# A change to a kernel

A Trainium2 kernel in Tile. Each change is traced through the code before it is run; then its result is given, and at the end why.

## The inputs

From the reference program:

~~~python
D_MODEL = 1024
BATCH = 1
SEQ = 512
DEPTH = 2
DEC_BATCH = 1
DEC_SEQ = 32
PAST_LEN = 128
CHUNK = 64
N_MEM = 256
BRANCH = 2 * D_MODEL
MIX_W = 3 * D_MODEL // 2
MEM_W = D_MODEL // 2
MEM_HEADS = 4
MEM_HD = MEM_W // MEM_HEADS
RW_HD = 64
RW_HEADS = MIX_W // RW_HD
LORA = 64
RW_PROJ = 3 * MIX_W + 2 * LORA
RW_IN = RW_PROJ + MEM_W + BRANCH
DF_HD = 64
DF_HEADS = MIX_W // (2 * DF_HD)
DF_VD = 2 * DF_HD
DF_IN = 3 * MIX_W + MEM_W + BRANCH
Q_BLOCK = 128
N_RWKV = (DEPTH + 1) // 2
N_DIFF = DEPTH // 2
EPS = 1e-6
GN_EPS = 64e-5
NEG_INF = -1e30
kernel_name = 'hybrid_rwkv7_diffattn_stream_step'
~~~

The reference program's inputs, by name, type and shape:

~~~text
x_prompt: float32 [1, 512, 1024]
mem_prompt: float32 [1, 256, 1024]
x_sample: float32 [1, 32, 1024]
state_rwkv: float32 [1, 1, 24, 64, 64]
state_shift: float32 [1, 1, 4736]
cache_k: float32 [1, 1, 128, 12, 128]
cache_v: float32 [1, 1, 128, 12, 128]
cache_mem_k: float32 [2, 1, 256, 4, 128]
cache_mem_v: float32 [2, 1, 256, 4, 128]
norm_w: float32 [2, 1024]
mem_norm_w: float32 [2, 1024]
w_mem_k: float32 [2, 1024, 512]
w_mem_v: float32 [2, 1024, 512]
w_out: float32 [2, 2048, 1024]
final_norm_w: float32 [1024]
rw_in: float32 [1, 1024, 7296]
rw_mu: float32 [1, 4736]
rw_w0: float32 [1, 1536]
rw_w_up: float32 [1, 64, 1536]
rw_a0: float32 [1, 1536]
rw_a_up: float32 [1, 64, 1536]
rw_k_k: float32 [1, 1536]
rw_k_a: float32 [1, 1536]
rw_r_k: float32 [1, 24, 64]
rw_ln_w: float32 [1, 1536]
rw_ln_b: float32 [1, 1536]
df_in: float32 [1, 1024, 7168]
df_lq1: float32 [1, 64]
df_lk1: float32 [1, 64]
df_lq2: float32 [1, 64]
df_lk2: float32 [1, 64]
df_subln: float32 [1, 128]
~~~

## The kernel

This version passes the check below. Parts that the changes do not touch are left out, as marked.

~~~python
import math
from contextlib import ExitStack
from itertools import chain, islice
import concourse.bass as bass
import concourse.tile as tile
from concourse import mybir
from concourse.masks import make_identity
F32 = mybir.dt.float32
F32R = mybir.dt.float32r
BF16 = mybir.dt.bfloat16
I32 = mybir.dt.int32
AF = mybir.ActivationFunctionType
ALU = mybir.AluOpType
AX = mybir.AxisListType
P = 128
D = 1024
KT = D // P
TP = 512
TS = 32
T = TP + TS
TH = T // 2
NS = 16
MIXW = 1536
NPAIR = MIXW // P
NMEM = 256
MH = 4
# ... lines 27 to 31 left out
QB, KB = 2, 1
# ... lines 33 to 35 left out
SGB = 2
HNB = 3
NGATED = 4
MADE = 6
# ... lines 40 to 80 left out
OUT_ORDER = [0, 1, 2, 3, 4, 5, 6, 7, 8, 9, 10, 12, 13, 14, 15, 11]
# ... lines 82 to 87 left out
ZW = 9 * P
# ... lines 89 to 94 left out
class Trunk:
    def __init__(self, ctx, tc, a, outs):
        self.ctx, self.tc, self.nc, self.a, self.o = ctx, tc, tc.nc, a, outs
    def pool(self, name, bufs, space=None, ctx=None, side=None):
        kw = {"reuse_waits": "tile", "side": side} if space is None else {"space": space}
        return (ctx or self.ctx).enter_context(self.tc.tile_pool(name=name, bufs=bufs, **kw))
    def order(self, later, first):
# ... lines 102 to 124 left out
        for src, n in rows:
# ... lines 126 to 128 left out
    def columns(self, par, name, pool=None, tag="m"):
        src, n = par
        out = self.c.tile([P, n], F32, name=name)
        ps = (pool or self.psm).tile([P, 512], F32, tag=tag, name="ps_par")
# ... lines 133 to 159 left out
    def consts_rwkv(self, c):
# ... lines 161 to 182 left out
        for c0, n, base in ((0, 4, 0), (4, 1, -2)):
            nc.gpsimd.iota(t4[:, c0 : c0 + n], pattern=[[-4, n], [-1, 2], [0, 64]], base=base, channel_multiplier=1,
# ... lines 185 to 199 left out
        for at, w in ((64, 1.0), (96, -2.0), (98, 1.0), (100, 1.0)):
            cl2 = c.tile([NCL * NBLK, 1], F32, name=f"cl{at}")
            self.ve.tensor_scalar(cl2[:], cl[:], float(at), None, ALU.is_ge)
# ... lines 203 to 212 left out
        self.nlam = self.c.tile([P, 1], F32, name="nlam")
# ... lines 214 to 218 left out
        nc.gpsimd.memset(self.q20[:], 1.0)
        nc.gpsimd.memset(self.uz[:].bitcast(F32), 0.0)
        nc.gpsimd.memset(self.rr[:].bitcast(F32), 0.0)
    def pads(self, t):
        for c0 in (1024 + 32, 1024 + 96):
            self.nc.gpsimd.memset(t[:, c0 : c0 + 32], 0.0)
    def load(self, src, c0):
        h = KT // 2
# ... lines 227 to 233 stand in the diff
        if self.made:
            return self.made.pop(0)
        w, todo = self.split(self.early.pop(0) if self.early else self.load(src, c0))
        for fn, _ in todo:
            fn()
# ... lines 239 to 247 stand in the diff
    def split(self, raw):
        hi = self.wp.tile([P, KT, P], F32R, tag="whi", name="whi", bufs=2)
        lo = self.wp.tile([P, KT, P], F32R, tag="wlo", name="wlo", bufs=2)
        todo = []
        for q in range(2):
            k = slice(q * KT // 2, (q + 1) * KT // 2)
            todo.append((lambda k=k, q=q: self.ae.copy(hi[:, k], raw[q][:]), 0.0))
            todo.append((lambda k=k, q=q: self.ve.tensor_tensor(lo[:, k], raw[q][:], hi[:, k].bitcast(F32), ALU.subtract),
                         LATER))
        return (hi, lo), todo
    def put_off(self, fn, us=0.0):
        self.later.append((fn, us))
        return fn
    def until(self, fn):
        while any(f is fn for f, _ in self.later):
            self.later.pop(0)[0]()
    def some(self, room):
# ... lines 265 to 267 left out
        if self.later and 0 < self.later[0][1] <= room and self.place_no > self.acted + 1:
            fn, us = self.later.pop(0)
            fn()
        if self.later and self.later[0][1] == 0:
            self.later.pop(0)[0]()
            self.acted = self.place_no
        return us
    def gemm(self, blocks, xs, evac, cols=T, parts=2):
        nc = self.nc
        h = cols // parts
        n = len(blocks)
        for s in range(parts):
            ps = self.psg.tile([P, 512], F32, tag="g", name="ps_g")
            out = ps[:, :h]
            v = slice(s * h, s * h + h)
            for b, ((hi, lo), (xh, xl)) in enumerate(zip(blocks, xs)):
                for k in range(KT):
                    self.te.matmul(out, hi[:, k, :], xh[:, k, v], start=(b == 0 and k == 0), stop=False)
                    self.te.matmul(out, hi[:, k, :], xl[:, k, v], start=False, stop=False)
                    self.te.matmul(out, lo[:, k, :], xh[:, k, v], start=False, stop=(b == n - 1 and k == KT - 1))
            evac(out, v)
    def proj(self, src, c0, evac):
        self.gemm([self.weights(src, c0)], [(self.hh, self.hl)], evac)
        self.used()
    def steps(self, w, evac):
        for v in (slice(0, TH), slice(TH, T)):
            if len(self.open) > 1:
                self.until(self.open.pop(0))
            ps = self.psg.tile([P, 512], F32, tag="g", name="ps_g")
            for k in range(KT):
                for t, x in ((0, self.hh), (0, self.hl), (1, self.hh)):
                    self.te.matmul(ps[:, :TH], w[t][:, k, :], x[:, k, v], start=k == 0 and x is self.hh and t == 0,
                                             stop=k == KT - 1 and t == 1)
                    if k == KT - 1 and t == 1:
                        self.open.append(evac(ps[:, :TH], v))
# ... lines 303 to 306 left out
    def inputs(self):
        a, w36, w12 = self.a, NPROJ - 1, 12
        w = a["rw_in"][0]
        self.ordered = True
        with ExitStack() as ctx:
# ... lines 312 to 322 left out
            def keys(*ks):
# ... lines 324 to 347 left out
            self.ident = self.c.tile([P, P], F32, name="ident")
# ... lines 349 to 360 left out
            rb, hs = two[:, :NMEM], two[:, NMEM : 2 * NMEM].rearrange("p (k t) -> p k t", k=KT)
            pk = [self.psg.tile([P, 512], F32, tag="g", name="ps_g") for _ in range(3)]
            pk.append(self.psx.tile([P, 512], F32, tag="x", name="ps_x"))
# ... lines 364 to 366 left out
            src, out = self.mem_source(0, 0)
# ... lines 368 to 378 left out
            def key(k):
# ... lines 380 to 400 left out
            def turned(k):
                ps = ps_t[k] = self.psc.tile([P, 512], F32, tag="c", name="ps_t")
                for i in range(4):
                    self.te.transpose(ps[:, i * P : i * P + P], xp[i][:, k * P : k * P + P], self.ident[:])
# ... lines 405 to 495 left out
    def shifted(self, j, tag, bufs, w=None):
        p = self.rp
        raw = self.raw0[0]
        self.raw0.reverse()
        made = {}
        def evac(ps, v):
# ... lines 502 to 505 left out
        def tail():
            self.ae.copy(self.shc[:, :, j : j + 1], raw[:, TP : T + 1 : TS].unsqueeze(2))
            made["out"] = p.tile([P, T], F32, tag=tag, name=tag, bufs=bufs)
# ... lines 509 to 548 left out
    def rw_prep(self, st, rkv):
# ... lines 550 to 577 left out
        def turned(q, s, dst, bias):
            h = slice(s * TH, s * TH + TH)
            ps = self.psm.tile([P, 512], F32, tag="m", name="ps_wa")
            self.te.matmul(ps[:, :TH], uh[:, q, :], self.lora[q][:, h], start=True, stop=False)
            self.te.matmul(ps[:, :TH], uz[:, q, :], self.lora[q][:, h], start=False, stop=True)
            self.ae.activation(dst[:, h], ps[:, :TH], AF.Tanh, bias=col(bias), scale=0.5)
# ... lines 584 to 635 left out
        for q, c0, n in ((0, 0, TP), (1, TP, TS)):
# ... lines 637 to 683 left out
        ps = [self.psm.tile([P, 512], F32, tag="m", name="ps_ats") for _ in range(2)]
# ... lines 685 to 709 left out
        ps = self.psm.tile([P, 512], F32, tag="m", name="ps_bts")
# ... lines 711 to 765 left out
    def rw_at(self, st):
        at, ats, sc2 = st["at"], st["ats"], st["sc2"]
# ... lines 768 to 775 left out
    def rw_merge(self, st):
        at, p = st["at"], self.rb2
# ... lines 778 to 785 left out
        ps = self.psx.tile([P, 512], F32, tag="x", name="ps_w1")
# ... lines 787 to 793 left out
        ps = self.psx.tile([P, 512], F32, tag="x", name="ps_w2")
# ... lines 795 to 800 left out
    def place(self, st, c):
        at, ats, sv, bt = (st[n] for n in ("at", "ats", "sv", "bt"))
        e = c % 2
        zs, ro = (self.H[1], self.H[0]) if e == 0 else (self.H[0], self.H[1])
        A = [at[:, e, f, c // 2] if c < 8 else ats[:, f] for f in (1 - e, e)]
        return e, zs, ro, A, sv[c // 4][:, c % 4, :], bt[c // 4][:, c % 4, :]
    def rw_values(self, st):
        avz, H = self.avz, self.H
        for sets in (((0, 8),), ((1, 3, 5, 7), (2, 4, 6))):
            yield
            ps = [self.psm.tile([P, 4, P], F32, tag="m", name=f"ps_v{cs[0]}") for cs in sets]
            for j in range(len(sets[0])):
                for h in range(2):
                    for q, cs in zip(ps, sets):
                        if j < len(cs):
                            _, zs, ro, A, cv, _ = self.place(st, cs[j])
# ... lines 817 to 821 left out
    def outputs(self, st, cs, ps, i):
        for h in range(2):
            for c in cs:
                _, _, ro, A, cv, _ = self.place(st, c)
# ... lines 826 to 831 left out
        ps = self.psc.tile([P, 4, P], F32, tag="c", name="ps_c")
# ... lines 833 to 865 left out
    def rw_sample(self, st):
# ... lines 867 to 871 left out
        ps = self.psm.tile([P, 4, P], F32, tag="m", name="ps_si")
        self.te.transpose(ps[:, 0, :], sl[:], self.ident[:])
# ... lines 874 to 881 left out
        ps = self.psx.tile([P, 4, P], F32, tag="x", name="ps_yc")
# ... lines 883 to 887 left out
    def lam_in(self):
        t = self.lamt = self.rk0.tile([P, 10, 64], F32, tag="gsq", name="lam", bufs=1)
        for j, n in enumerate(("df_lq1", "df_lk1", "df_lq2", "df_lk2")):
            self.se.dma_start(t[:, j, :], self.a[n].to_broadcast([P, 64]))
    def lam_out(self):
# ... lines 893 to 896 left out
        self.ve.scalar_tensor_tensor(self.nlam[:], ls[:, 1:2], -LAM_INIT, ls[:, 0:1], ALU.add, ALU.subtract)
    def shift_out(self):
        ps = self.psm.tile([P, 512], F32, tag="m", name="ps_sh")
        so = self.ma.tile([2 * NPROJ, P], F32, name="sho")
        self.te.transpose(ps[: 2 * NPROJ, :P], self.shc[:].rearrange("p q j -> p (q j)"), self.ident[:])
        self.ae.copy(so[:], ps[: 2 * NPROJ, :P])
        for q, n in ((0, 3), (1, 9)):
            self.se.dma_start(self.o[n][0, 0].rearrange("(j p) -> j p", p=P), so[q * NPROJ : q * NPROJ + NPROJ, :])
    def state_out(self, S, dst):
        nc, p = self.nc, self.rk0
        ps = self.psm.tile([P, 4, P], F32, tag="m", name="ps_so")
        self.te.transpose(ps[:, 0, :], S[:], self.ident[:])
        so = p.tile([P, 64], F32, tag="so", name="so", bufs=1)
        for h in range(2):
# ... lines 911 to 919 stand in the diff
            if not self.ordered:
                return gated()
            done.append(self.put_off(gated, 0.43))
            return gated
        done = []
        def get():
            self.until(done[-1])
            return sg
        return sg, get, evac
    def gate(self, src, c0):
        self.gates += 1
        sg, _, evac = self.gate_evac(self.gates)
        self.proj(src, c0, evac)
        return sg
    def dest(self, g, sg):
        return self.o1[g] if self.o1 else sg
    def put(self, g, t):
        self.out.add(g)
        if not self.o1:
            self.se.dma_start(self.oscr[g // 8][:, g % 8, :], t[:])
    def rw_finish(self, st):
# ... lines 941 to 959 left out
        for q, c0, n in ((0, 0, TP), (1, TP, TS)):
            ps = (self.psm if q else self.psx).tile([P, 512], F32, tag="m" if q else "x", name="ps_y")
            if q == 0:
                for i in range(4):
                    self.te.transpose(ps[:, i * P : i * P + P], yt[:, i, :], self.ident[:])
            else:
                self.te.transpose(ps[:, :P], yt[:, 4, :], self.ident[:])
            self.ve.scalar_tensor_tensor(bv[:, c0 : c0 + n], ps[:, :n], self.lnw[:, pr : pr + 1], bv[:, c0 : c0 + n],
                                         ALU.mult, ALU.add)
        yield
        sg = st["gate"]()
        self.ve.scalar_tensor_tensor(sg[:], sg[:], 0.5, bv[:], ALU.mult, ALU.mult)
        self.put(pr, sg)
    def mem_tiles(self):
        return [self.mp.tile([P, KT, NMEM], F32R, name=n) for n in ("mmh", "mml")]
    def mem_split(self, i, k, mo, mh, ml):
        for j, t in enumerate(mo, k):
# ... lines 977 to 1004 left out
        ps = ps_pool.tile([P, 512], F32, tag=ps_tag, name="ps_mkt")
# ... lines 1006 to 1023 left out
    def mem_kv(self, i, mh, ml, kind, ps_pool, ps_tag):
        src, out = self.mem_source(i, kind)
# ... lines 1026 to 1035 left out
    def mem_block(self, i, kind, h, mh, ml, w, out, ps_pool, ps_tag):
# ... lines 1037 to 1039 left out
        ps = self.psg.tile([P, 512], F32, tag="g", name="ps_g")
        for k in range(KT):
            for u, x in ((0, mh), (0, ml), (1, mh)):
                end = k == KT - 1 and u == 1
# ... lines 1044 to 1050 left out
    def softmax(self, ps, n, p, pt=None):
# ... lines 1052 to 1063 left out
    def query_evac(self, p, bufs=1):
        q = p.tile([P, T], F32, tag="mq", name="mq", bufs=bufs)
        return q, lambda ps, v: self.ae.mul(q[:, v], ps, P ** -0.5)
    def mem_steps(self, st, i, h, p, two):
# ... lines 1068 to 1071 left out
        def values():
            mv = p.tile([P, 2, P], F32, tag="mhv", name="mhv", bufs=two)
            cv = p.tile([P, 2, P], F32, tag="cmv", name="cmv", bufs=two)
            self.se.dma_start(mv[:], self.mem[i, 1][h][:].rearrange("p (j c) -> p j c", j=2))
            self.se.dma_start(cv[:], a["cache_mem_v"][i, 0, :, h, :].rearrange("(j p) d -> p j d", p=P))
            return mv, cv
        self.se.dma_start(ct[:], a["cache_mem_k"][i, 0, :, h, :].rearrange("(j p) d -> p j d", p=P))
        self.se.dma_start(mk[:], self.mem[i, 0][h][:])
        if two > 1:
            mv, cv = values()
        yield
        ck = p.tile([P, NMEM], F32, tag="cmk", name="cmk")
        ps = self.psm.tile([P, 512], F32, tag="m", name="ps_ck")
        for j in range(2):
            self.te.transpose(ps[:, j * P : j * P + P], ct[:, j, :], self.ident[:])
        self.ae.copy(ck[:], ps[:, :NMEM])
        groups, made = ((0, 1), (2, 3), (4,)), []
        def scores(tiles):
            ps = self.psm.tile([P, 512], F32, tag="m", name="ps_mm")
            for u, t in enumerate(tiles):
# ... lines 1092 to 1098 left out
            pt = p.tile([P, 2, NMEM], F32, tag="mp", name="mp", bufs=2)
# ... lines 1100 to 1102 left out
            made.append((tiles, pt, rs))
        def weighted():
            tiles, pt, rs = made[-1]
# ... lines 1106 to 1108 left out
        def turned(tiles, pt, _):
            k = len(tiles)
            ps = self.psm.tile([P, 512], F32, tag="m", name="ps_mt2")
            for j in range(2):
                for u in range(k):
                    c = (j * k + u) * P
                    self.te.transpose(ps[:, c : c + P], pt[:, u, j * P : j * P + P], self.ident[:])
            c, d = tiles[0] * P, P - TS if tiles[0] == 4 else 0
            self.ae.copy(pT[:, :, c : c + k * P - d], ps[:, : 2 * k * P].rearrange("p (j c) -> p j c", j=2)[:, :, d:])
# ... lines 1118 to 1123 left out
        if two == 1:
            mv, cv = values()
        pT = p.tile([P, 2, T], F32, tag="mpT", name="mpT")
        turned(*made[0])
        yield
        scores(groups[2])
        yield
        weighted()
        yield
        turned(*made[1])
        yield
        turned(*made[2])
# ... lines 1136 to 1144 stand in the diff
        self.put(12 + h, g)
    def fetch(self, p, g):
        hi = p.tile([P, T], F32R, name=f"hi{g}")
        if self.o1:
            op, tag = self.lows.get(g, (p, f"lo{g}"))
            return hi, op.tile([P, T], F32R, tag=tag, name=f"lo{g}"), self.o1[g][:]
        lo = p.tile([P, T], F32R, name=f"lo{g}")
        t = lo[:].bitcast(F32)
        self.se.dma_start(t, self.oscr[g // 8][:, g % 8, :])
        return hi, lo, t
    def gated(self, g, hi, lo, t):
        self.ae.copy(hi[:], t)
        (self.nc.gpsimd if g % 2 and self.o1 else self.ve).tensor_tensor(lo[:], t, hi[:].bitcast(F32), ALU.subtract)
        return hi, lo
    def put_split(self, tiles):
        hi, lo, t = tiles
        self.put_off(lambda: self.ae.copy(hi[:], t))
        self.last_split = self.put_off(lambda: self.ve.tensor_tensor(lo[:], t, hi[:].bitcast(F32), ALU.subtract), LATER)
    def w_out_blocks(self, i):
        w = self.a["w_out"][i]
        todo = [(0, 0), (1, 0), (0, 1), (1, 1)] + [(k, q) for k in range(2, KT) for q in range(2)]
        return [(w[q * D : (q + 1) * D, :], k * P) for k, q in todo]
    def w_out(self, i, p, order, consume, extra=None, o=None):
        came, o = [], o or {}
        left = [g for g in order if g not in o]
        def fetch(n=1):
            while left and len(came) < n and (self.o1 or left[0] in self.out):
                g = left.pop(0)
                came.append((g, self.fetch(p, g)))
        def ahead(n):
            for _ in range(n):
                fetch()
                if came:
                    g, t = came.pop(0)
                    o[g] = self.gated(g, *t)
                    fetch(depth)
        depth = 4 if self.o1 else NGATED
        fetch(depth)
        half = [[g for g in order if g // 8 == q] for q in range(2)]
        units = [(k, q, half[q][4 * j : 4 * j + 4], j == 1) for q in range(2) for j in range(2) for k in range(2)]
        units += [(k, q, half[q], True) for k in range(2, KT) for q in range(2)]
        ws, ps = {}, {}
        halves = [slice(0, TH), slice(TH, T)]
        def products():
            for k, q, gs, last in units:
                if (k, q) not in ws:
                    ws[k, q] = self.weights(None, 0)
                hi, lo = ws[k, q]
                ahead(len([g for g in gs if g not in o]))
                if q == 0 and k not in ps:
                    pool, tag = (self.psc, "c") if k == 1 else (self.psg, "g")
                    ps[k] = [pool.tile([P, 512], F32, tag=tag, name="ps_g") for _ in range(2)]
                end = q == 1 and last
                for vs in [halves] if k < 2 else [[v] for v in halves]:
                    for j, g in enumerate(gs):
                        if k < 2 and (j + k) % 2 == 0:
                            ahead(1)
                        if end and extra is not None and j == len(gs) // 2:
                            extra(k, vs)
                        for v in vs:
                            out = ps[k][v.start // TH][:, :TH]
                            wh, wl = hi[:, g % 8, :], lo[:, g % 8, :]
# ... lines 1207 to 1227 left out
        ps = self.psx.tile([P, 512], F32, tag="x", name="ps_n")
# ... lines 1229 to 1238 left out
    def layer0(self, mem):
# ... lines 1240 to 1242 left out
        self.o1 = None
        self.oscr = [self.dp.tile([P, KT, T], F32, name=f"oscr{q}") for q in range(2)]
        mctx, rctx = ExitStack(), self.rctx
        with ExitStack() as ctx:
# ... lines 1247 to 1267 left out
            def go(kind, pr):
                if kind == "rsq":
                    self.rsqrt(self.r20[:], self.q20[:], self.rk0, "nt")
                elif 0 <= pr < NPAIR:
# ... lines 1272 to 1274 left out
                    if (kind, pr) not in run:
                        it = run[kind, pr] = self.rw_prep(sts[pr], rkv[pr]) if kind == "prep" else make[kind](sts[pr])
# ... lines 1277 to 1298 left out
            def add_mems(i, kind, hl):
                src, out = self.mem_source(i, kind)
# ... lines 1301 to 1304 left out
            mems, came, made = [{} for _ in range(MH)], [], {}
# ... lines 1306 to 1336 left out
            def stream():
                raws = [self.load(*b[:2]) for b in blocks[:2]]
# ... lines 1339 to 1341 left out
                for i, (_, _, make) in enumerate(blocks):
                    wt, todo = wt
# ... lines 1344 to 1378 left out
            self.zr.append(self.rb2.tile([P, ZW], F32, name="zr2"))
# ... lines 1380 to 1384 left out
            self.at.append(self.rb2.tile([P, 2, 2, 4, 2, 64], F32, name="at2"))
# ... lines 1386 to 1399 left out
            for pr in range(NPAIR):
# ... lines 1401 to 1446 left out
                if pr + 3 == NPAIR:
# ... lines 1448 to 1453 left out
                    early = self.pool("wo0e", 1, ctx=mctx, side="right")
# ... lines 1455 to 1464 left out
        with ExitStack() as ctx:
# ... lines 1466 to 1476 left out
            def residual(k, vs):
                if vs[0].start == 0:
                    rows(k + 1)
                for v in vs:
                    ps = self.psm.tile([P, 512], F32, tag="m", name="ps_x")
                    o = v.start // P * P
                    for c in range(o, v.stop, P):
                        t = min(c, T - P) - o
                        self.te.transpose(ps[:, t : t + P], xs[k][:, c // P, :], self.ident[:])
                    self.ae.copy(self.x1[:, k, v], ps[:, v.start - o : v.stop - o])
            def consume(k, ps, v):
# ... lines 1488 to 1490 left out
                if k > 1:
                    next(again, None)
            rows(0)
            self.ahead = after[2:] + [(self.a[n][1], h * P) for n in ("w_mem_k", "w_mem_v") for h in range(MH)] + self.blocks1()
            wout, ahead = self.w_out(0, p, OUT_ORDER, consume, residual, made)
            def both():
                yield from main
                for _ in range(2):
                    self.early.append(self.load(*self.ahead.pop(0)))
# ... lines 1500 to 1502 left out
            def fill2(n):
                for i in range(n):
                    next(both, None)
                    if i % 6 == 5:
                        self.some(LATER)
            for kind, n in TAIL:
                if kind == "split":
                    ahead(1)
# ... lines 1511 to 1513 left out
            for _ in both:
                pass
            while self.later:
                self.later.pop(0)[0]()
            self.ordered = False
            rs = self.token_rms((sums,), p)
            kv = chain(*(self.mem_kv(1, mh, ml, kind, self.psm, "m") for kind in range(2)))
            next(kv)
            pr = [self.psc.tile([P, 512], F32, tag="c", name="ps_r") for _ in range(2)]
            for i in range(5):
                n = P if i < 4 else TS
                dg = p.tile([P, P], F32, tag="dg", name="dg", bufs=2)
                self.ve.tensor_scalar(dg[:], self.ident[:], rs[:, i : i + 1], None, ALU.mult)
                c = i % 4 * P
                self.te.matmul(pr[i // 4][:, c : c + n], self.ones[:], dg[:, P - n :], start=True, stop=True)
            for k in range(KT):
                h = p.tile([P, T], F32, tag="hn", name="hn", bufs=HNB)
                for q, c, n in ((0, 0, TP), (1, TP, TS)):
                    self.ve.scalar_tensor_tensor(h[:, c : c + n], self.x1[:, k, c : c + n], self.nw[1][:, k : k + 1],
                                                   pr[q][:, :n], ALU.mult, ALU.mult)
                self.ae.copy(self.hh[:, k, :], h[:])
                nc.gpsimd.tensor_tensor(self.hl[:, k, :], h[:], self.hh[:, k, :].bitcast(F32), ALU.subtract)
                next(kv, None)
            for _ in kv:
                pass
        mctx.close()
        self.kctx.close()
    def blocks1(self):
# ... lines 1542 to 1554 stand in the diff
        w = a["df_in"][0]
        op = self.pool("o1", 1)
        self.o1 = [op.tile([P, T], F32, tag=f"og{g}", name=f"og{g}") for g in range(16)]
        order, made = list(range(8)) + [12, 13, 14, 15, 8, 9, 10, 11], {}
        self.lows = {g: (op, f"og{order[i - 2]}") for i, g in enumerate(order) if i > 1}
        with ExitStack() as ctx:
            with ExitStack() as c2:
                self.dfp = p = self.pool("df", 1, ctx=c2)
                m1 = c2.enter_context(ExitStack())
                mp = self.pool("mem1a", 1, ctx=m1, side="right")
                nlam = self.nlam
# ... lines 1566 to 1571 stand in the diff
                        r = slice(64 - 64 * m, P - 64 * m)
                        nc.gpsimd.memset(t[r, m, :].bitcast(F32), 0.0)
                pe, early = [], iter(order[:MADE])
                def aside():
                    if pe:
                        made.update({g: self.gated(g, *self.fetch(pe[0], g)) for g in islice(early, 2)})
                def free():
                    m1.close()
                    pe.append(self.pool("wo1e", 1, ctx=ctx, side="right"))
                self.groups(w, p, mp, nlam, aside, free)
# ... lines 1582 to 1586 left out
            rows = [P] * 4 + [TS]
            def transposed(s, pool, tag, tiles=range(5)):
                for i in tiles:
                    ps = pool[i].tile([P, 512], F32, tag=tag[i], name="ps_f")
                    for k in range(4):
                        c = min(i * P, T - P)
                        self.te.transpose(ps[:, k * P : k * P + P], self.x1[:, 4 * s + k, c : c + P], self.ident[:])
                    yield i, slice(P - rows[i], P), ps
            def consume(k, ps, v):
                x = self.x1[:, k, v]
                if k == KT - 1:
                    cuts = (TH, 3 * P, TP, T) if v.start else (0, TH)
# ... lines 1599 to 1602 left out
                    if not v.start:
                        pn.append(begun((0, 1), self.psx, "x"))
                        pn.append(begun((2, 3, 4), self.psc, "c"))
# ... lines 1606 to 1609 left out
                if k == 3 and v.start:
                    for i, n, pf in transposed(0, [self.psm] * 5, "mmmmm"):
                        self.ve.tensor_tensor(ys[i][n, :512], pf[n, :], fw[n, :512], ALU.mult)
            last = p.tile([P, T], F32, name="last")
            rs, invd, epsd = (p.tile([P, n], F32, name=f"fr{i}") for i, n in enumerate((5, 1, 5)))
# ... lines 1615 to 1617 left out
            def begun(tiles, pool, tag):
                ps = pool.tile([P, 512], F32, tag=tag, name="ps_n")
                self.te.matmul(ps[:, : len(tiles)], self.ones[:], epsd[:, : len(tiles)], start=True, stop=False)
                for j, i in enumerate(tiles):
# ... lines 1622 to 1624 left out
            def finish(tiles):
                ps = pn.pop(0)
                for j, i in enumerate(tiles):
                    c = min(i * P, T - P)
                    self.te.matmul(ps[:, j : j + 1], last[:, c : c + P], invd[:], start=False, stop=i == tiles[-1])
                v = slice(tiles[0], tiles[-1] + 1)
                self.rsqrt(rs[:, v], ps[:, : len(tiles)], p, f"tm_t{tiles[0]}")
                for i, n, pf in transposed(1, [self.psm, self.psm, self.psc, self.psm, self.psg], "mmcmg", tiles):
# ... lines 1633 to 1636 left out
            for _ in self.w_out(1, p, order, consume, o=made)[0]:
                pass
        self.hctx.close()
    def block(self, w, c0, evac, pieces=()):
        pieces, steps = list(pieces), self.steps(self.weights(w, c0), evac)
        for i in range(6 * KT):
            while pieces and pieces[0][0] <= i:
                pieces.pop(0)[1]()
            next(steps)
# ... lines 1646 to 1690 stand in the diff
                st["c"] = h * P
            def query(st):
                def evac(ps, v):
                    if not v.start:
# ... lines 1695 to 1720 stand in the diff
    def cached(self, gr, n):
        h = 4 * gr["hg"]
        self.se.dma_start(gr["c" + n][:], self.a["cache_" + n][0, 0, :, h : h + 4])
    def diff_head(self, gr, j, p, nlam):
        h, o = 4 * gr["hg"] + j, self.o
        st, rows = {}, [slice(0, 64), slice(64, P)]
        def parts():
            qs = st["qs"] = self.qs[h % 2]
            qp = st["qp"] = p.tile([P, 2, T], F32R, tag="qp", name="qp", bufs=QB)
            st["kh"] = p.tile([P, 2, T], F32R, tag="kh", name="kh", bufs=QB)
            st["kz"] = self.kz[h % 2]
            def keys(ps, c):
# ... lines 1733 to 1742 stand in the diff
                    self.ae.mul(hi, ps[rows[m], :], 0.125)
                    self.ve.scalar_tensor_tensor(qp[rows[1 - m], m, c], ps[rows[m], :], 0.125, hi.bitcast(F32),
# ... lines 1745 to 1759 stand in the diff
                ps = self.psc.tile([P, 512], F32, tag="c", name="ps_s")
                c = slice(t * P, t * P + P)
                self.te.matmul(ps[:, :n], st["qp"][:, m, c], st["kh"][:, m, :n], start=True, stop=False)
                self.te.matmul(ps[:, :n], st["qp"][:, m, c], st["kz"][:, m, :n], start=False, stop=True)
                self.ve.memset(ps[:64, n - 64 : n], -1e30)
                S.append(ps[:, :n])
            pt, rs = self.softmax(S, n, p)
            self.combine(pt, rs, n, nlam)
            st["pt", t] = pt
        def probs(t):
            n = (t + 1) * P
            ps = self.psm.tile([P, 512], F32, tag="m", name="ps_aT")
            for i in range(t + 1):
                self.te.transpose(ps[:, i * P : i * P + P], st["pt", t][:, 0, i * P : i * P + P], self.ident[:])
            st["aT", t] = p.tile([P, 512], F32, tag="aT", name="aT", bufs=2)
            self.ae.copy(st["aT", t][:, :n], ps[:, :n])
        def weighted(t):
# ... lines 1777 to 1783 stand in the diff
        def steps():
            k, kh, kz = st["k"], st["kh"], st["kz"]
            for m in range(2):
                hi = kh[rows[m], m, :]
                self.ae.copy(hi, k[rows[m], :])
                self.se.dma_start(kh[rows[1 - m], m, :].bitcast(F32), hi.bitcast(F32))
                self.ve.tensor_tensor(kz[rows[m], m, :], k[rows[m], :], hi.bitcast(F32), ALU.subtract)
            if j == 0:
                self.cached(gr, "k")
            yield
            turned(k, 4)
            if j == 0:
                ps = self.psm.tile([P, 512], F32, tag="m", name="ps_ckT")
                for i in range(4):
                    self.te.transpose(ps[:, i * P : i * P + P], gr["ck"][:, i, :], self.ident[:])
                self.ae.copy(gr["ckT"][:, :, :P], ps[:].rearrange("p (j c) -> p j c", j=4))
            self.ae.copy(gr["ckT"][:, j, P:], k[:, TP:])
            yield
            scores(0)
            yield
            scores(1)
            yield
            ps = self.psm.tile([P, 512], F32, tag="m", name="ps_sc")
            self.te.matmul(ps[:, : P + TS], st["qs"][:], gr["ckT"][:, j, :], start=True, stop=True)
            for m in range(2):
                self.ae.copy(gr["ssb"][32 * j : 32 * j + 32, m, :], ps[m * TS : m * TS + TS, : P + TS])
            probs(0)
# ... lines 1811 to 1821 stand in the diff
            scores(2)
            probs(1)
            yield
            weighted(0)
            yield
            scores(3)
            yield
            probs(2)
# ... lines 1830 to 1838 left out
        return parts, steps()
    def diff_end(self, gr, nlam):
        hg, p, ssb, vs, ss, o = gr["hg"], self.dfp, gr["ssb"], gr["vs"], gr["ss"], self.o
        _, srs = self.softmax([ssb[:, m, :] for m in range(2)], P + TS, p, ssb)
        self.combine(ssb, srs, P + TS, nlam)
        for i, n in ((0, 10), (1, 11)):
            self.se.dma_start(o[n][0, 0, :, 4 * hg : 4 * hg + 4, :], vs[:, i])
        self.ve.tensor_scalar(ss[:, 1, :], ss[:, 0, :], 1.0 / P, EPS, ALU.mult, ALU.add)
        self.rsqrt(ss[:, 2, :], ss[:, 1, :], p, "nt16")
        ps = self.psm.tile([P, 512], F32, tag="m", name="ps_saT")
        self.te.transpose(ps[:, :P], ssb[:, 0, :P], self.ident[:])
        self.te.transpose(ps[:TS, P : 2 * P], ssb[:, 0, P:160], self.ident[:])
        aT = p.tile([P, 512], F32, tag="aT", name="aTs", bufs=2)
        self.ae.copy(aT[:, :P], ps[:, :P])
        self.ae.copy(aT[:TS, P : 2 * P], ps[:TS, P : 2 * P])
        yield
        po = self.psx.tile([P, 512], F32, tag="x", name="ps_os")
        for j in range(4):
            rj = slice(32 * j, 32 * j + 32)
            self.te.matmul(po[rj, :P], aT[:, rj], gr["cv"][:, j, :], start=True, stop=False,
                             tile_position=(0, 32 * j))
        for j in range(4):
            rj = slice(32 * j, 32 * j + 32)
            self.te.matmul(po[rj, :P], aT[:TS, P + 32 * j : P + 32 * j + 32], vs[:, 1, j, :], start=False, stop=True,
                             tile_position=(0, 32 * j))
        os_ = p.tile([P, P], F32, tag="os", name="os")
        self.ve.tensor_copy(os_[:], po[:, :P])
# ... lines 1866 to 1873 left out
        self.te.transpose(psT[:, :P], os_[:], self.ident[:])
# ... lines 1875 to 1877 left out
        while True:
            j, sg = ask
            on = gr["on"][j]
            for t in range(4):
                self.ve.tensor_scalar(on[:, t, :], on[:, t, :], ss[:, 2, 4 * j + t : 4 * j + t + 1], None, ALU.mult)
            ps = self.psm.tile([P, 512], F32, tag="m", name="ps_oT")
            for t in range(4):
                self.te.transpose(ps[:, t * P : t * P + P], on[:, t, :], self.ident[:])
            g = self.dest(4 * hg + j, sg)
            self.ve.scalar_tensor_tensor(g[:, :TP], ps[:], self.subs, sg[:, :TP], ALU.mult, ALU.mult)
            self.ve.tensor_tensor(g[:, TP:], oT[:, 32 * j : 32 * j + 32], sg[:, TP:], ALU.mult)
            ask = yield
    def combine(self, pt, rs, n, nlam):
        nc = self.nc
        self.ve.tensor_tensor(rs[:, 1:2], rs[:, 1:2], nlam, ALU.mult)
        self.ve.tensor_scalar(pt[:, 1, :n], pt[:, 1, :n], rs[:, 1:2], None, ALU.mult)
        self.ve.scalar_tensor_tensor(pt[:, 0, :n], pt[:, 0, :n], rs[:, 0:1], pt[:, 1, :n], ALU.mult, ALU.add)
    def run(self):
        PS = bass.MemoryType.PSUM
        self.dp = self.pool("scr", 1, space=bass.MemoryType.DRAM)
        self.psg = self.pool("psg", 3, space=PS)
        self.psm = self.pool("psm", 2, space=PS)
        self.psx = self.pool("psx", 1, space=PS)
        self.psc = self.pool("psc", 2, space=PS)
        self.mem, self.out = {}, set()
        self.ordered, self.later, self.open = False, [], []
        self.place_no = self.acted = 0
        nc = self.nc
        self.te, self.ve, self.ae, self.se = (Queue(self, e) for e in (nc.tensor, nc.vector, nc.scalar, nc.sync))
# ... lines 1907 to 1909 left out
        self.hh = hp.tile([P, KT, T], F32R, name="hh")
        self.hl = hp.tile([P, KT, T], F32R, name="hl")
        self.wp = self.pool("w", 1)
        gp = self.pool("gate", 1)
        self.sg2, self.gates = gp.tile([P, SGB * T], F32, name="sg2"), 0
        self.sg = [self.sg2[:, i * T : i * T + T] for i in range(SGB)]
        self.rctx = ExitStack()
        self.rb = self.pool("rwb", 1, ctx=self.rctx)
        self.zr = [self.rb.tile([P, ZW], F32, name=f"zr{i}") for i in range(2)]
        self.at = [self.rb.tile([P, 2, 2, 4, 2, 64], F32, name=f"at{i}") for i in range(2)]
        self.svs = [self.rb.tile([P, 1, P], F32, name=f"svs{i}") for i in range(2)]
        self.avz = self.rb.tile([P, 2, 5, P], F32, name="avz")
        self.bv = [self.rb.tile([P, T], F32, name=f"bv{i}") for i in range(2)]
        self.kctx = ExitStack()
        self.rk0 = self.pool("rwk", 1, ctx=self.kctx, side="right")
# ... lines 1925 to 1931 stand in the diff
        self.layer1()
def tile_kernel(tc, *args):
    with ExitStack() as ctx:
        Trunk(ctx, tc, dict(zip(_INS, args)), args[len(_INS):]).run()
_INS = ['x_prompt', 'mem_prompt', 'x_sample', 'state_rwkv', 'state_shift', 'cache_k', 'cache_v', 'cache_mem_k',
        'cache_mem_v', 'norm_w', 'mem_norm_w', 'w_mem_k', 'w_mem_v', 'w_out', 'final_norm_w', 'rw_in', 'rw_mu', 'rw_w0',
        'rw_w_up', 'rw_a0', 'rw_a_up', 'rw_k_k', 'rw_k_a', 'rw_r_k', 'rw_ln_w', 'rw_ln_b', 'df_in', 'df_lq1', 'df_lk1',
# ... lines 1939 to 1942 left out
def kernel(**inputs):
# ... lines 1944 to 1948 left out
    for name in _INS:
        v = _np.ascontiguousarray(inputs[name])
        arrays[f"in_{name}_dram"] = v
        args.append(nc.dram_tensor(f"in_{name}_dram", v.shape, mybir.dt.from_np(v.dtype), kind="ExternalInput").ap())
    for i, shape in enumerate(_OUTS):
        args.append(nc.dram_tensor(f"out_{i}_dram", shape, F32, kind="ExternalOutput").ap())
# ... lines 1955 to 1957 left out
    return tuple(r.results[0][f"out_{i}_dram"] for i in range(len(_OUTS)))
~~~

## The check

Each version is built for the chip and then run in the instruction-level simulator with its race detector on. The run must end, and the outputs must be finite and agree with the reference within bounds. A version can fail by a data race, a semaphore race, a deadlock, NaN or inf, wrong values, a read of memory that it has not written, or a refusal by the build. The simulator fills memory that was never written with NaN and refuses most reads of bytes that still belong to an earlier tile. Tile gives a tile its slot at its first write; tiles of one tag take their slots in the order in which the code first writes them, while other ready work may be reordered; a deadlock over slots is found when the kernel is built.

## Change 1, to the kernel above

~~~diff
--- before.py
+++ after.py
@@ -227,7 +227,11 @@
         raws = []
         for q in range(2):
             raw = self.wp.tile([P, h, P], F32, tag="raw", name="raw", bufs=RAWS)
-            self.se.dma_start(raw[:], src[q * h * P : (q + 1) * h * P, c0 : c0 + P].rearrange("(k p) c -> p k c", p=P))
+            if isinstance(c0, tuple):
+                k, c = 2 * c0[0] + q, c0[1]
+                self.se.dma_start(raw[:], src[k * P : k * P + P, c : c + 4 * P].rearrange("p (j c) -> p j c", c=P))
+            else:
+                self.se.dma_start(raw[:], src[q * h * P : (q + 1) * h * P, c0 : c0 + P].rearrange("(k p) c -> p k c", p=P))
             raws.append(raw)
         return raws
     def weights(self, src, c0):
@@ -239,9 +243,11 @@
         return w
     def used(self):
         if self.early:
-            w, todo = self.split(self.early.pop(0))
+            raws = self.early.pop(0)
+            w, todo = self.split(raws)
             for fn, _ in todo:
                 fn()
+            self.raws = [*self.raws[-1:], raws]
             self.made.append(w)
         if self.ahead:
             self.early.append(self.load(*self.ahead.pop(0)))
@@ -911,9 +917,9 @@
             hc = slice(64 * h, 64 * h + 64)
             self.ae.copy(so[hc, :], ps[hc, 0, hc])
         self.se.dma_start(dst.rearrange("h v k -> (h v) k"), so[:])
-    def gate_evac(self, n):
+    def gate_evac(self, n, sg=None):
         nc = self.nc
-        sg = self.sg[n % SGB]
+        sg = self.sg[n % SGB] if sg is None else sg
         def evac(ps, v):
             self.ae.activation(sg[:, v], ps, AF.Tanh, scale=0.5)
             gated = lambda: self.ve.scalar_tensor_tensor(sg[:, v], sg[:, v], 1.0, ps, ALU.add, ALU.mult)
@@ -1136,9 +1142,8 @@
         yield
         sg = st["gate"]()
         g = self.dest(12 + h, sg)
-        pool, tag = (self.psm, "m") if self.ordered else (self.psg, "g")
         for c0, n, val in ((0, TP, mv), (TP, TS, cv)):
-            po = pool.tile([P, 512], F32, tag=tag, name="ps_mo")
+            po = self.psm.tile([P, 512], F32, tag="m", name="ps_mo")
             for j in range(2):
                 self.te.matmul(po[:, :n], val[:, j, :], pT[:, j, c0 : c0 + n], start=j == 0, stop=j == 1)
             self.ve.scalar_tensor_tensor(g[:, c0 : c0 + n], sg[:, c0 : c0 + n], 0.5, po[:, :n], ALU.mult, ALU.mult)
@@ -1542,13 +1547,17 @@
         w = self.a["df_in"][0]
         cols = []
         for hg in range(3):
-            for h in range(4 * hg, 4 * hg + 4):
-                cols += [MIXW + h * P, h * P, 2 * MIXW + h * P]
+            cols += [(b, 2 * MIXW + 4 * hg * P) for b in range(KT // 2)]
             g = [3 * MIXW + 512 + h * P for h in range(4 * hg, 4 * hg + 4)]
+            for j in range(4):
+                h = 4 * hg + j
+                cols += [MIXW + h * P, h * P]
+                if hg < 2 or j == 1:
+                    cols.append(g[j - (hg == 2)])
             if hg < 2:
-                q, m = ([c + h * P for h in (2 * hg, 2 * hg + 1)] for c in (3 * MIXW, 3 * MIXW + 512 + MIXW))
-                g = [g[0], q[0], g[1], g[2], q[1], g[3], m[0], m[1]]
-            cols += g
+                cols += [c + h * P for c in (3 * MIXW, 3 * MIXW + 512 + MIXW) for h in (2 * hg, 2 * hg + 1)]
+            else:
+                cols += g[1:]
         return [(w, c) for c in cols] + self.w_out_blocks(1)
     def layer1(self):
         nc, a, o = self.nc, self.a, self.o
@@ -1566,6 +1575,10 @@
                 self.qs = [p.tile([P, P], F32, name=f"qs{i}") for i in range(2)]
                 for t in self.qs:
                     nc.gpsimd.memset(t[:], 0.0)
+                self.hs = mp.tile([P, KT, TS], F32, name="hs")
+                for k in range(0, KT, 2):
+                    nc.gpsimd.tensor_tensor(self.hs[:, k : k + 2], self.hh[:, k : k + 2, TP:].bitcast(F32),
+                                            self.hl[:, k : k + 2, TP:].bitcast(F32), ALU.add)
                 self.kz = [p.tile([P, 2, T], F32R, name=f"kz{i}") for i in range(2)]
                 for t in self.kz:
                     for m in range(2):
@@ -1646,45 +1659,80 @@
         self.used()
         for _, fn in pieces:
             fn()
+    def values(self, w, hg, p, pieces):
+        pools = [(self.psg, "g")] * 3 + [(self.psc, "c")] * 2
+        ps = [pool.tile([P, 512], F32, tag=tag, name="ps_vt") for pool, tag in pools]
+        for b in range(KT // 2):
+            todo = list(pieces[b])
+            hi, lo = self.weights(w, None)
+            raws = self.raws[0]
+            flat = [t[:].rearrange("p k c -> p (k c)") for t in (hi, lo)]
+            for u in range(2):
+                for j in range(4):
+                    o = slice(32 * j, 32 * j + 32)
+                    self.te.matmul(ps[4][o, :P], self.hs[:, 2 * b + u, :], raws[u][:, j, :], start=b == 0 and u == 0,
+                                   stop=b == KT // 2 - 1 and u == 1, tile_position=(0, 32 * j))
+            order = [(u, t) for u in range(2) for t in range(4)]
+            if b == KT // 2 - 1:
+                order.sort(key=lambda x: x[1])
+                vt = p.tile([P, 4, 4, P], F32, tag="vt", name="vt")
+                vs = p.tile([TS, 2, 4, P], F32, tag="vs", name="vs")
+                for j in range(4):
+                    self.ae.copy(vs[:, 1, j, :], ps[4][32 * j : 32 * j + 32, :P])
+            for n, (u, t) in enumerate(order):
+                while todo and todo[0][0] <= 3 * n:
+                    todo.pop(0)[1]()
+                k, c = 2 * b + u, slice(t * P, t * P + P)
+                wh, wl = (x[:, u * 512 : u * 512 + 512] for x in flat)
+                for x, y in ((self.hh, wh), (self.hl, wh), (self.hh, wl)):
+                    self.te.matmul(ps[t][:], x[:, k, c], y, start=k == 0 and x is self.hh and y is wh,
+                                   stop=k == KT - 1 and y is wl)
+                if k == KT - 1:
+                    self.ae.copy(vt[:, t], ps[t][:].rearrange("p (j c) -> p j c", c=P))
+                    self.se.dma_start(self.o[5][0, 0, c, 4 * hg : 4 * hg + 4, :], vt[:, t])
+            self.used()
+            for _, fn in todo:
+                fn()
+        return vt, vs
     def groups(self, w, p, mp, nlam, aside, free):
-        late = []
+        step = lambda it, *at: [(i, lambda: next(it, None)) for i in at]
+        during = [[]] * 4
         for hg in range(3):
-            gr = self.diff_group(hg, p)
+            gr = self.diff_group(hg, p, *self.values(w, hg, p, during))
             heads = [self.diff_head(gr, j, p, nlam) for j in range(4)]
-            sgs, fins, prev = [], [], None
-            step = lambda it, *at: [(i, lambda: next(it, None)) for i in at]
-            def gate(c0, pieces):
+            prev, end = None, self.diff_end(gr, nlam)
+            fin = lambda j, at, end=end, hg=hg: (at, lambda: end.send((j, self.o1[4 * hg + j])))
+            def gate(c0, pieces, sg=None):
                 self.gates += 1
-                sg, _, evac = self.gate_evac(self.gates)
+                sg, _, evac = self.gate_evac(self.gates, sg)
                 self.block(w, 3 * MIXW + 512 + c0, evac, pieces)
                 return sg
             for j, (parts, it) in enumerate(heads):
-                h = 4 * hg + j
-                before = step(prev, 10, 20, 30, 40, 45) if j else late
-                k, q, v = parts()
-                self.block(w, MIXW + h * P, k, before)
+                h, own = 4 * hg + j, hg < 2 or j == 1
+                k, q = parts()
+                dense = hg == 2 and j in (1, 3)
+                self.block(w, MIXW + h * P, k, step(prev, *((4, 10, 16, 22, 28, 34, 42) if dense else (10, 20, 30, 40, 45)))
+                           if j else ())
                 if not j and hg == 2:
                     free()
                 next(it)
-                self.block(w, h * P, q, step(prev, 6, 18, 30, 42) if j else ())
+                self.block(w, h * P, q, (step(prev, *((6, 14, 22, 32, 42) if dense else (6, 18, 30, 42))) if j else [])
+                           + ([] if own else step(it, 44)))
                 if j:
                     aside()
                 if j == 3 and hg < 2:
                     mem = [self.mem_turn(1, 2 * hg + i, mp) for i in range(2)]
                     for _ in range(2):
                         next(mem[0][1])
-                self.block(w, 2 * MIXW + h * P, v, step(it, 6, 16, 28, 40))
+                if own:
+                    g = h - (hg == 2)
+                    gate(g * P, step(it, 6, 16, 28, 40), self.o1[g][:])
                 prev = it
-            end = self.diff_end(gr, nlam)
-            fin = lambda j, at: (at, lambda: end.send((j, sgs[j])))
-            g0 = 4 * hg * P
-            sgs.append(gate(g0, step(prev, 10, 20, 30, 40, 45)))
             if hg == 2:
-                sgs.append(gate(g0 + P, step(prev, 6, 18, 30, 42)))
+                gate(9 * P, step(prev, 6, 14, 22, 30, 38, 46), self.o1[9][:])
                 aside()
-                sgs.append(gate(g0 + 2 * P, step(end, 2, 10, 18) + [fin(0, 22), fin(1, 36)]))
-                sgs.append(gate(g0 + 3 * P, [fin(2, 16)]))
-                fin(3, 0)[1]()
+                gate(10 * P, step(prev, 6, 14, 22, 30, 38, 46), self.o1[10][:])
+                gate(11 * P, step(end, 4, 14, 24) + [fin(0, 30), fin(1, 36), fin(2, 42), fin(3, 47)], self.o1[11][:])
                 break
             (st0, m0), (st1, m1) = mem
             for st, h in ((st0, 2 * hg), (st1, 2 * hg + 1)):
@@ -1695,26 +1743,24 @@
                         st["q"], st["evac"] = self.query_evac(mp)
                     st["evac"](ps, v)
                 return evac
-            self.block(w, 3 * MIXW + st0["c"], query(st0), step(m0, 2) + step(prev, 6, 18, 30, 42))
-            sgs.append(gate(g0 + P, step(end, 8, 20, 44)))
-            sgs.append(gate(g0 + 2 * P, [fin(0, 8)] + step(m0, 14, 14, 28, 28) + step(m1, 30, 30) + [fin(1, 38)]))
-            self.block(w, 3 * MIXW + st1["c"], query(st1), step(m0, 4, 14, 14) + step(m1, 20) + step(m0, 28, 40))
-            sgs.append(gate(g0 + 3 * P, [fin(2, 10)] + step(m1, 22, 22, 36, 36)))
-            sg0 = gate(MIXW + st0["c"], [fin(3, 10)])
+            self.block(w, 3 * MIXW + st0["c"], query(st0), step(m0, 2) + step(prev, 10, 20, 30, 40, 45))
+            self.block(w, 3 * MIXW + st1["c"], query(st1),
+                       step(prev, 6) + step(m0, 10, 10) + step(prev, 18) + step(m0, 24, 24) + step(prev, 30, 42) + step(m0, 46))
+            sg0 = gate(MIXW + st0["c"], step(end, 8, 20) + step(m0, 24, 24, 34) + step(end, 40) + step(m1, 44, 44))
             st0["gate"] = lambda sg0=sg0: sg0
-            sg1 = gate(MIXW + st1["c"], step(m0, 8) + step(m1, 16, 26, 26, 38))
+            sg1 = gate(MIXW + st1["c"], step(m0, 6) + [fin(0, 12)] + step(m0, 16) + step(m1, 20, 24, 24) + [fin(1, 30)]
+                       + step(m1, 36, 36))
             st1["gate"] = lambda sg1=sg1: sg1
-            late = step(m1, 8, 22)
+            during = [[fin(2, 0)] + step(m1, 6, 12, 12), [fin(3, 0)] + step(m1, 6, 12), step(m1, 0), []]
     def mem_turn(self, i, h, p):
         st = {}
         it = self.mem_steps(st, i, h, p, 1)
         return st, it
-    def diff_group(self, hg, p):
-        a, gr = self.a, {"hg": hg, "on": []}
+    def diff_group(self, hg, p, vt, vs):
+        gr = {"hg": hg, "on": [], "vt": vt, "vs": vs}
         gr["ck"] = p.tile([P, 4, P], F32, tag="ck", name="ck")
         gr["cv"] = p.tile([P, 4, P], F32, tag="cv", name="cv")
         gr["ckT"] = p.tile([P, 4, P + TS], F32, tag="ckT", name="ckT")
-        gr["vs"] = p.tile([TS, 2, 4, P], F32, tag="vs", name="vs")
         gr["ssb"] = p.tile([P, 2, 160], F32, tag="ssb", name="ssb")
         gr["ss"] = p.tile([P, 3, 16], F32, tag="oss", name="oss")
         return gr
@@ -1733,10 +1779,6 @@
                 if not c.start:
                     st["k"] = p.tile([P, T], F32, tag="k", name="k", bufs=KB)
                 self.ae.copy(st["k"][:, c], ps)
-            def values(ps, c):
-                if not c.start:
-                    st["v"] = p.tile([P, T], F32, tag="v", name="v", bufs=KB)
-                self.ae.copy(st["v"][:, c], ps)
             def queries(ps, c):
                 for m in range(2):
                     hi = qp[rows[m], m, c]
@@ -1745,15 +1787,14 @@
                                                    ALU.mult, ALU.subtract)
                     if c.start:
                         self.ae.mul(qs[rows[m], m * TS : m * TS + TS], ps[rows[m], TH - TS :], 0.125)
-            return keys, queries, values
+            return keys, queries
         def turned(x, n):
-            t = p.tile([P, 4, P], F32, tag="kt" if n == 4 else "vt", name="kt" if n == 4 else "vt", bufs=n - 3)
+            t = p.tile([P, 4, P], F32, tag="kt", name="kt")
             ps = self.psm.tile([P, 512], F32, tag="m", name="ps_kv")
             for i in range(4):
                 self.te.transpose(ps[:, i * P : i * P + P], x[:, i * P : i * P + P], self.ident[:])
             self.ae.copy(t[:], ps[:].rearrange("p (j c) -> p j c", j=4))
             self.se.dma_start(o[n][0, 0, :, h, :].rearrange("(i p) d -> p i d", p=P), t[:])
-            return t
         def scores(t):
             n, S = (t + 1) * P, []
             for m in range(2):
@@ -1777,7 +1818,7 @@
             aT, ot = st["aT", t], st["ot"]
             po = self.psx.tile([P, 512], F32, tag="x", name="ps_o")
             for i in range(t + 1):
-                self.te.matmul(po[:, :P], aT[:, i * P : i * P + P], st["vt"][:, i, :], start=i == 0, stop=i == t)
+                self.te.matmul(po[:, :P], aT[:, i * P : i * P + P], gr["vt"][:, i, j, :], start=i == 0, stop=i == t)
             self.ve.tensor_copy(ot[:, t, :], po[:, :P])
             jk = p.tile([P, P], F32, tag="jk", name="jk", bufs=2)
             self.ae.activation(jk[:], ot[:, t, :], AF.Square, accum_out=gr["ss"][:, 0, 4 * j + t : 4 * j + t + 1])
@@ -1811,11 +1852,9 @@
             yield
             if j == 0:
                 self.cached(gr, "v")
-            st["vt"] = turned(st["v"], 5)
             ps = self.psm.tile([P, 512], F32, tag="m", name="ps_kvs")
-            for i, x in enumerate((k, st["v"])):
-                self.te.transpose(ps[:, i * P : i * P + P], x[:, T - P :], self.ident[:])
-            self.ae.copy(gr["vs"][:, :, j, :], ps[P - TS :, :256].rearrange("p (j c) -> p j c", j=2))
+            self.te.transpose(ps[:, :P], k[:, T - P :], self.ident[:])
+            self.ae.copy(gr["vs"][:, 0, j, :], ps[P - TS :, :P])
             st["ot"] = p.tile([P, 4, P], F32, tag="ot", name="ot", bufs=4)
             gr["on"].append(st["ot"])
             yield
@@ -1925,7 +1964,7 @@
         self.q20, self.r20 = (self.rk0.tile([P, NS + 10], F32, name=f"q20{i}") for i in range(2))
         self.yt = [self.rk0.tile([P, 5, P], F32, name="yt1")]
         self.bv.append(self.rk0.tile([P, T], F32, name="bv3"))
-        self.early, self.made, self.ahead = [], [], []
+        self.early, self.made, self.ahead, self.raws = [], [], [], []
         self.mctx = ExitStack()
         self.mp = self.pool("mem0", 1, ctx=self.mctx)
         self.layer0(self.inputs())
~~~

### Trace

1. The diff, hunk by hunk.
- `load`: a tuple `c0` loads rows `k*P..k*P+P` and 512 columns into tag `raw`.
- `used`: keeps the last two `raws` in `self.raws`.
- `gate_evac`: optional destination `sg`.
- `mem_steps`: `ps_mo` always comes from `psm`, tag `m`.
- `blocks1`: new block order, four tuple blocks per group.
- `layer1`: `self.hs` [128, 8, 32] in pool `mp` (`mem1a`, context `m1`).
- `values`: five PSUM tiles (3 of tag `g`, 2 of tag `c`), plus `vt` [128,4,4,128] and `vs`.
- `groups`: new schedule, gates written into `self.o1[g]`, `during` pieces.
- `diff_group`, `diff_head`: `v` evacuation removed, `gr["vt"]` and `gr["vs"][:, 0]` used.
- `run`: `self.raws = []`.

2. `load` shapes. With `h = 4`, `raw` is [128, 4, 128]. The source is [128, 512] viewed as `p j c` with `c=128`, which is the same shape. For b = 0..3 and q = 0..1, k runs 0..7, so rows reach 1023. Columns for hg = 2 are 3072+1024 = 4096 to 4608 = 3*MIXW, the end of the value section.

3. Block order against consumption. For hg < 2 the list is 4 value blocks, then k, q, gate per head, then 4608 + h*128 twice and 6656 + h*128 twice. `groups` consumes values, k/q/gate, two queries and two `gate(MIXW + c)` at 5120+1536 = 6656, which matches. For hg = 2, j = 1 appends `g[0]`, and `gate(g * P)` has g = 9−1 = 8. Then `g[1:]` are 9, 10, 11. The counts are 20+20+16 = 56 = 7168/128 blocks.

4. Flat layout in `values`. `split` writes `hi[:, 0:4]` from `raw[0]` and `hi[:, 4:8]` from `raw[1]`. So `flat[:, u*512 : u*512+512]` is row block k = 2b+u over four heads. `ps[t]` gets 128 tokens × 512 columns, one bank. `start` is set only at k = 0 on the first of the three products, and `stop` at k = 7 on the last. `vt[:, t]` is then [token, head, d], and `gr["vt"][:, i, j, :]` indexes it in that order.

5. `ps[4]`. Four groups share one bank in four different quadrants, each with its own `start`. The Trainium skill, "PSUM — Partial Sum Buffer", states that the first-matmul flag clears bits only on the quadrants it writes, so the groups are independent. The output partition `32*j` equals the column tile position. Both operands are F32, `hs` and `raws[u]`.

6. Is `self.raws[0]` the block that `weights` returns? In steady state, `used()` after block i−1 splits block i+1 and leaves `[i, i+1]`, while `made.pop(0)` yields block i. This holds when `made` runs two deep. Keeping the raw tiles of i and i+1 while all of i+2 loads takes six raw slots. The value of `RAWS` and the priming of `made` are left out.

7. PSUM slots. `psg` has 3 slots and `psc` has 2, and `values` holds all five until b = 3. The pieces in `during` are `fin(2)`, `fin(3)` and steps of `m1`. The printed `fin` body uses `psm` (`ps_oT`), and the printed `mem_steps` uses `psm`, now including `ps_mo`. The old `psg` choice there would have waited on the held slots, and the hunk removes it. The two mem gates' `g` tiles are evacuated directly because `self.ordered` is False.

8. Writers of `self.hs`. It is written once, before `groups`, by four GpSimd adds of `hh` and `hl` columns 512..544 from SBUF. Layer 0 wrote those columns through `self.ae.copy(self.hh[:, k, :], h[:])` and the `hl` subtract. Its readers are the `ps[4]` matmuls in each call of `values`.

9. Lifetime of `self.hs`. The question is whether a read follows `m1.close()`.
- `free()` runs at `if not j and hg == 2`, after the key block of head 8.
- `self.values(w, 2, p, during)` is traced at the top of the hg = 2 trip, before that point. All three reads of `hs` precede the close.
- The `m1` steps of group 1 also lie in that `values` call.

10. Step counts of `m1`, a memory head. It gets 2 steps (44, 44), then 3+2, then 3+2+1 in `during`, 13 in total. The old schedule gave 2+1+4+4+2 = 13. For `m0` the new count is 2+1+5+3+2 = 13 against the old 2+1+4+5+1 = 13.
- `m0` receives 11 steps before `st0["gate"]` is set. The old schedule gave 12, so the gate read is still reached after assignment.
- `m1` receives 7 steps before `st1["gate"]` is set, against 11 before.
- `m0` step 4 comes after block q0 has filled `mq`.

11. Shared tag `mq` with bufs=1. In block q1, `query(st1)` allocates a second `mq` at step i = 23, where the first half is evacuated. Its slot frees only when all readers of `st0["q"]` finish.
- The `m0` steps fall at 10, 10 (steps 4, 5), 24, 24 (6, 7) and 46 (8). Then 9, 10, 11 come in the next block.
- From the tail, with 13 steps: 13 is the gate segment, 12 `turned(made[2])`, 11 `turned(made[1])`, 10 `weighted`, and 9 `scores(groups[2])`. This assumes step 13 is the last segment. If the generator needs only 12 steps, each index drops by one.
- In the old order, `m0` had 7 steps before block q1 and steps 8, 9, 10 at positions 4, 14, 14. So `scores(groups[2])` came before position 23.
- Now `scores(groups[2])` is step 8 or 9, traced after the first write of `st1["q"]`. It multiplies the queries of tile 4, and the line reading `st["q"]` is among those left out, but `q` is the only query tile of that head.

12. Does that close a cycle? The write `self.ae.mul(q1[:, v], ps, ...)` waits for the release of `q0`, which waits for `m0`'s later score matmuls. With in-order queues this is a hang, since ScalarE holds the mul ahead of the softmax work that frees `psm` for those matmuls. Tile may reorder other ready work, and `self.ordered` is False here, so the mul can be deferred.
- While it waits, both halves of block q1 hold two `g` slots.
- The third slot serves the first half of the `sg0` gate, and its second half reuses that slot.
- The score matmuls need tag `m` slots, first written in code order. Between positions 23 and the scores those tiles belong to `m0`, `prev` and `end`. None of them reads `q1`; the first reader is a later `m1` step.
- `m1`'s tiles `ct`, `mk`, `mv`, `mpT` wait on `m0`'s releases, which come earlier in code.
- The printed lines therefore show no cycle if reordering is free. The `Queue` wrapper is left out, and it decides whether the order is pinned when `ordered` is False.

13. Tags `vt` and `vs`, bufs=1. The next group's tiles are first written at b = 3. All `weighted` reads and the three `end` steps (8, 20, 40) precede that. `vs[:, 1]` is written in `values` and `vs[:, 0, j]` per head, before the output DMAs in `diff_end`.

14. In-place gates. `fin` passes the tile `self.o1[4*hg+j]`, sliced as `sg[:, :TP]`, and `dest` returns the same tile, so the overlap is exact. For hg = 2, `fin(3, 47)` pops after the evacuation at i = 47's predecessor. The second-half `evac` fires with the 48th matmul, and whether the yield precedes it must be counted.
- The loop runs i = 0..47 and pops pieces with position ≤ i before `next(steps)`.
- So `fin(3)` runs before the 48th `next`, that is after 47 matmuls at most, given one yield per matmul (6*KT = 48).
- `evac` of columns 272..544 of `o1[11]` comes only with matmul 48.

15. Consequence. `fin(3)` reads `sg[:, :TP]` and `sg[:, TP:]` of `og11`, whose columns 272..543 nothing has written yet. `aside` covers only groups 0..5 (`MADE = 6`). Those bytes are unwritten or belong to an earlier layer-0 tile. The later `evac` would also overwrite the result with the bare gate.

16. Weighing. The read of step 15 occurs on every schedule, because program order fixes the dependency. The slot question of step 12 is possible only, though it would show earlier, at build. SBUF growth (`vt` 8 KiB against 4 KiB plus `v`, `hs` 1 KiB) cannot be totalled. The forecast is a refused read of unwritten or stale bytes in `og11`, with a build deadlock or plain wrong values behind it.

Verdict before the run: it reads memory that it has not written, or goes out of bounds (chance of passing: 6 in 100).

### Result

The version read memory that it had not written, or went out of bounds.

~~~text
RuntimeError: Attempt to read data for sbuf tensor og11_12343 (id: 1159) accessed memory that's potentially conflicting with
  - hi9_10680 (line 1152, 
~~~

## Trying a fix

Steps 14 and 15 found this fault: `og11` in the message is `self.o1[11]`, read by `fin(3, 47)` before the 48th product evacuates its second half, where bytes still belong to `hi9`, made by `fetch` at line 1152. The message is cut after that line number.

~~~diff
--- before.py
+++ after.py
@@ -1733,5 +1733,5 @@
                 aside()
                 gate(10 * P, step(prev, 6, 14, 22, 30, 38, 46), self.o1[10][:])
-                gate(11 * P, step(end, 4, 14, 24) + [fin(0, 30), fin(1, 36), fin(2, 42), fin(3, 47)], self.o1[11][:])
+                gate(11 * P, step(end, 4, 14, 24) + [fin(0, 30), fin(1, 36), fin(2, 42), fin(3, 48)], self.o1[11][:])
                 break
             (st0, m0), (st1, m1) = mem
~~~

`block` counts i to 47, so a piece at 48 is left for the loop after `used()`, behind both evacuations of `og11`; the earlier schedule also finished head 11 there. `fin(0)` to `fin(2)` read gates of completed blocks. No tile or space is added. What may still be hidden is a wrong pair in `self.raws`, since its priming is left out. Chance of passing: 73 in 100.

The patched version passed the check.

The pass confirms that `fin(3, 48)` waits for both evacuations of `og11`; the patched version was not run on a chip. It cures the fault and adds no more order than needed. It gives up only the place of the last finish among the products of its own gate block. The `mq` and `self.raws` doubts did not fail this check. No other printed place needs the same mend.

## Why change 1 failed

Dependencies follow trace order, so a read traced before its writer gets no wait for it; the rule comes from the code's order. Before the change, `fin(3, 0)[1]()` ran after `gate` had returned. A chip would be harmed too (not run): the products would use stale bytes, and the later `evac` would overwrite columns 272..543 with the bare gate.

The trace in hindsight. Steps 14 and 15 decided it, with the right cause. Step 14 rested on the unprinted yield in `steps`, and both results fit one yield per matmul. Its remark that `fin(3, 47)` pops after an evacuation at the index before 47 is false: with that count the block evacuates only at indices 23 and 47. The bullets of the same step give the right order. Steps 6, 10, 11 and 12 rested on left-out lines (`RAWS`, the middle of `mem_steps`, `Queue`).

The patched version built and ran with that schedule otherwise unchanged. This closes the `mq` slot question of steps 11 and 12 and the space doubt of step 16, and it settles the `self.raws[0]` pairing of step 6 for this check. Step 15 left the earlier tile unnamed and offered a layer-0 tile as one possibility; the message names `hi9`.

To carry over. When a schedule places a consumer of a block's output as a piece inside that same block, count the piece's position against the step that traces the last evacuation. In `block`, pieces are popped before `next(steps)`, so even the last loop index comes before that write.
